# A change to a kernel

A Trainium2 kernel in raw Bass. Each change is traced through the code before it is run; then its result is given, and at the end why.

## The inputs

From the reference program:

~~~python
D_MODEL = 1024
BATCH = 1
SEQ = 256
DEPTH = 1
DEC_BATCH = 1
DEC_SEQ = 2048
PAST_LEN = 128
N_ATTN_HEADS = 4
QK_DIM = 64
V_DIM = 2 * QK_DIM
ATTN_WIDTH = N_ATTN_HEADS * V_DIM
QK_WIDTH = N_ATTN_HEADS * 2 * QK_DIM
N_FOURIER_GROUPS = 4
FOURIER_GROUP_DIM = 128
FOURIER_WIDTH = N_FOURIER_GROUPS * FOURIER_GROUP_DIM
MIX_WIDTH = ATTN_WIDTH + FOURIER_WIDTH
IN_WIDTH = 2 * QK_WIDTH + ATTN_WIDTH + FOURIER_WIDTH
D_FF = -(-8 * D_MODEL // (3 * 256)) * 256
ROPE_THETA = 10000.0
Q_BLOCK = 128
LN_EPS = 1e-5
ALPHA = (2 * DEPTH) ** 0.25
BETA = (8 * DEPTH) ** -0.25
N_MOD = 6
kernel_name = 'hymba_fnet_diffattn_deepnorm_encoder'
_drawn_inputs = setup_inputs
def setup_inputs(seed: int = 0) -> dict:
    key = jax.random.key(seed)
    ks = jax.random.split(key, 24)
    nrm = lambda k, shape, s: jax.random.normal(k, shape, jnp.float32) * s
    w_in = nrm(ks[4], (DEPTH, D_MODEL, IN_WIDTH), D_MODEL ** -0.5)
    v_scale = jnp.concatenate([jnp.ones((2 * QK_WIDTH,), jnp.float32),
                               jnp.full((ATTN_WIDTH,), BETA, jnp.float32),
                               jnp.ones((FOURIER_WIDTH,), jnp.float32)])
    w_in = w_in * v_scale
    return {
        'x_prompt': nrm(ks[0], (BATCH, SEQ, D_MODEL), 1.0),
        'x_sample': nrm(ks[1], (DEC_BATCH, DEC_SEQ, D_MODEL), 1.0),
        'c_prompt': nrm(ks[2], (BATCH, D_MODEL), 1.0),
        'c_sample': nrm(ks[3], (DEC_BATCH, D_MODEL), 1.0),
        'w_ada': nrm(ks[5], (DEPTH, D_MODEL, N_MOD * D_MODEL), 0.1 * D_MODEL ** -0.5),
        'b_ada': nrm(ks[6], (DEPTH, N_MOD * D_MODEL), 0.01),
        'w_in': w_in,
        'lambda_q1': nrm(ks[7], (DEPTH, QK_DIM), 0.1),
        'lambda_k1': nrm(ks[8], (DEPTH, QK_DIM), 0.1),
        'lambda_q2': nrm(ks[9], (DEPTH, QK_DIM), 0.1),
        'lambda_k2': nrm(ks[10], (DEPTH, QK_DIM), 0.1),
        'subln_g': 1.0 + nrm(ks[11], (DEPTH, V_DIM), 0.02),
        'w_fourier': nrm(ks[12], (DEPTH, N_FOURIER_GROUPS, FOURIER_GROUP_DIM, FOURIER_GROUP_DIM), FOURIER_GROUP_DIM ** -0.5),
        'w_out': nrm(ks[13], (DEPTH, MIX_WIDTH, D_MODEL), BETA * MIX_WIDTH ** -0.5),
        'ln1_g': 1.0 + nrm(ks[14], (DEPTH, D_MODEL), 0.02),
        'ln1_b': nrm(ks[15], (DEPTH, D_MODEL), 0.02),
        'w_gate': nrm(ks[16], (DEPTH, D_MODEL, D_FF), BETA * D_MODEL ** -0.5),
        'w_up': nrm(ks[17], (DEPTH, D_MODEL, D_FF), BETA * D_MODEL ** -0.5),
        'w_down': nrm(ks[18], (DEPTH, D_FF, D_MODEL), BETA * D_FF ** -0.5),
        'ln2_g': 1.0 + nrm(ks[19], (DEPTH, D_MODEL), 0.02),
        'ln2_b': nrm(ks[20], (DEPTH, D_MODEL), 0.02),
    }
def setup_inputs(seed=0):
    import zlib
    import numpy as np
    out = dict(_drawn_inputs(seed))
    spreads = {}
    factors = {'lambda_q1': 31.712,
     'lambda_k1': 49.64,
     'lambda_q2': 24.467,
     'lambda_k2': 38.392,
     'subln_g': 61.69,
     'ln1_g': 23.651,
     'ln1_b': 23.459,
     'ln2_g': 23.545,
     'ln2_b': 24.214,
     'w_gate': 4.852,
     'w_up': 4.733,
     'w_down': 4.731}
    for name, (base, spread) in spreads.items():
        noise = np.random.default_rng([zlib.crc32(name.encode()), seed]).standard_normal(out[name].shape)
        drawn = base * np.exp(spread * noise) if base else spread * noise
        out[name] = __import__('jax').numpy.asarray(drawn.astype(out[name].dtype))
    for name, factor in factors.items():
        out[name] = (out[name] * factor).astype(out[name].dtype)
    return out
~~~

## The kernel

This version passes the check below. Parts that the changes do not touch are left out, as marked.

~~~python
from contextlib import ExitStack
import concourse.bass as bass
from concourse import mybir
F32 = mybir.dt.float32
F32R = mybir.dt.float32r
ALU = mybir.AluOpType
ACT = mybir.ActivationFunctionType
AX_X = mybir.AxisListType.X
P = 128
D = 1024
KD = D // P
PROMPT, SAMPLE = 256, 2048
PT, ST = PROMPT // P, SAMPLE // P
NT = PT + ST
HEADS, QK, MAPS = 4, 64, 2
GROUPS = 4
WIDTH = 2048
MOD = 6 * D
FF = 2816
FT = FF // P
EPS = 1e-5
F32_MAX = 3.4028234663852886e38
ALPHA = 2 ** 0.25
LAMBDA_INIT = 0.8 - 0.6
BLOCK_TILES = 6
SH1, SC1, G1, SH2, SC2, G2 = range(6)
class Scope:
    def __init__(self, nc, ctx, tag):
        self.nc, self.ctx, self.tag = nc, ctx, tag
        self.sems = []
        ctx.callback(self.release)
    def sb(self, name, shape, dt=F32):
        return self.ctx.enter_context(self.nc.sbuf_tensor(f"{self.tag}_{name}", shape, dt))
    def ps(self, name, shape, dt=F32):
        return self.ctx.enter_context(self.nc.psum_tensor(f"{self.tag}_{name}", shape, dt))
    def sem(self, name):
        self.sems.append(self.nc.alloc_semaphore(f"{self.tag}_{name}"))
        return self.sems[-1]
    def release(self):
        if self.sems:
            self.nc.clear_and_free_semaphores(self.sems)
            self.nc.all_engine_barrier()
class Chain:
    def __init__(self, eng):
        self.eng = eng
    def step(self, ins):
        return ins
    def wait(self):
        self.eng.drain()
def over_tiles(eng, body, chains=(), per_tile=()):
    body(0, 0)
    body(1, 1)
    starts = [c.base + c.n for c in chains]
    with eng.Fori(0, (NT - 4) // 2) as j:
        for c, s, k in zip(chains, starts, per_tile):
            c.base, c.n = s + 2 * k * j, 0
        body(2 + 2 * j, 0)
        body(3 + 2 * j, 1)
        for c, k in zip(chains, per_tile):
            assert c.n == 2 * k, (c.n, k)
    for c, s, k in zip(chains, starts, per_tile):
        c.base, c.n = s + (NT - 4) * k, 0
    body(NT - 2, 0)
    body(NT - 1, 1)
def at(t, n):
    return not isinstance(t, int) or t >= n
def last(t):
    return isinstance(t, int) and t == NT - 1
# ... lines 69 to 92 stand in the diff
        RING, HALF, NCH = 4, MOD // 2, MOD // 2 // 512
        wa = s.sb("wa", [P, RING, HALF])
        c_in = s.sb("c_in", [P, KD, 2])
        c_silu = s.sb("c_silu", [P, KD, 2])
        bias = s.sb("bias", [2, MOD])
        rows = s.sb("rows", [2, MOD])
        lam_v = s.sb("lam_v", [1, 4, QK])
        lam_p = s.sb("lam_p", [1, 2, QK])
        lam_s = s.sb("lam_s", [1, 8])
        exp_work = s.sb("exp_work", [1, 4, 2])
        exp_bits = s.sb("exp_bits", [1, 2], mybir.dt.int32)
        acc = s.ps("acc", [2, NCH, 512])
        cols = s.ps("cols", [P, 32, 2])
        lamb = s.ps("lamb", [P, 512])
        in_landed, c_landed, silu_done = s.sem("in_landed"), s.sem("c_landed"), s.sem("silu_done")
        w_landed = [s.sem(f"w_landed{i}") for i in range(RING)]
        w_used, rows_done = s.sem("w_used"), s.sem("rows_done")
        cols_done = s.sem("cols_done")
        lam_diff, lamb_done, stored = s.sem("lam_diff"), s.sem("lamb_done"), s.sem("stored")
        dve_step, kept = s.sem("dve_step"), s.sem("kept")
        chunks = [(h, k) for h in range(2) for k in range(KD)]
        block = ctx.enter_context(nc.Block())
        @block.sync
        def _(sp):
            sp.dma_start(c_in[:], cT).then_inc(c_landed, 16)
            for i, (h, k) in enumerate(chunks):
                if i >= RING:
                    sp.wait_ge(w_used, i - RING + 1)
                sp.dma_start(wa[:, i % RING, :],
                             w_ada[k * P:(k + 1) * P, h * HALF:(h + 1) * HALF]).then_inc(w_landed[i % RING], 16)
                if i == 0:
                    for r in range(2):
                        sp.dma_start(bias[r:r + 1, :], b_ada).then_inc(in_landed, 16)
                    sp.dma_start(lam_v[:], lam_in).then_inc(in_landed, 16)
                    sp.dma_start(keep["ident"][:], keep["ident_in"]).then_inc(in_landed, 16)
                    sp.dma_start(keep["subln"][:], keep["subln_in"]).then_inc(in_landed, 16)
            sp.wait_ge(rows_done, 2 * NCH)
            sp.dma_start(mod_rows, rows[:]).then_inc(stored, 16)
            sp.wait_ge(stored, 16)
        @block.scalar
        def _(act):
            act.wait_ge(c_landed, 16)
            nc.scalar.activation(c_silu[:], c_in[:], ACT.Silu).then_inc(silu_done, 1)
        @block.tensor
        def _(pe):
            pe.wait_ge(silu_done, 1)
            for i, (h, k) in enumerate(chunks):
                pe.wait_ge(w_landed[i % RING], 16 * (i // RING + 1))
                if k == 0 and h:
                    pe.wait_ge(rows_done, NCH * h)
                for n in range(NCH):
                    m = nc.tensor.matmul(acc[:, n, :], c_silu[:, k, :], wa[:, i % RING, n * 512:(n + 1) * 512],
                                         start=(k == 0), stop=(k == KD - 1))
                m.then_inc(w_used, 1)
            pe.wait_ge(in_landed, 16 * 5)
            pe.wait_ge(lam_diff, 1)
            pe.wait_ge(kept, 1)
            nc.tensor.matmul(lamb[:, 0:1], keep["ones"][0:1, :], lam_s[:, 5:6], start=True, stop=True).then_inc(lamb_done, 1)
            pe.wait_ge(rows_done, 2 * NCH)
            for n in range(32):
                part = (SH1, SC1, SH2, SC2)[n // KD] * D + (n % KD) * P
                m = nc.tensor.transpose(cols[:, n, :], rows[:, part:part + P], keep["ident"][0:2, 0:2])
            m.then_inc(cols_done, 1)
        @block.vector
        def _(dve):
            chain = Chain(dve)
# ... lines 159 to 163 left out
            nc.vector.tensor_reduce(lam_s[:, 0:2], lam_p[:], AX_X, ALU.add)
            chain.wait()
            exponential(nc, dve, lam_s[:, 2:4], lam_s[:, 0:2], exp_work, exp_bits[:])
            chain.step(nc.vector.tensor_tensor(lam_s[:, 4:5], lam_s[:, 3:4], lam_s[:, 2:3], ALU.subtract))
            chain.wait()
            nc.vector.tensor_scalar(lam_s[:, 5:6], lam_s[:, 4:5], -LAMBDA_INIT, None, ALU.add).then_inc(lam_diff, 1)
            for h in range(2):
                dve.wait_ge(w_used, KD * (h + 1))
                for n in range(NCH):
                    col = slice(h * HALF + n * 512, h * HALF + (n + 1) * 512)
                    nc.vector.tensor_tensor(rows[:, col], acc[:, n, :], bias[:, col], ALU.add).then_inc(rows_done, 1)
# ... lines 175 to 185 left out
            for n in range(4):
                add = 1.0 if n % 2 else 0.0
                nc.vector.tensor_scalar(keep["mod"][:, n * KD:(n + 1) * KD, :], cols[:, n * KD:(n + 1) * KD, :],
                                        add, None, ALU.add)
def project(nc, keep, x, w_in, rope, q_d, k_d, v_d, u_d):
    with ExitStack() as ctx:
# ... lines 192 to 198 left out
        h_hi = s.sb("h_hi", [P, 2, KD, P], F32R)
        h_lo = s.sb("h_lo", [P, 2, KD, P], F32R)
# ... lines 201 to 216 left out
        hhi_done, hlo_done = s.sem("hhi_done"), s.sem("hlo_done")
# ... lines 218 to 268 left out
        def _(act):
            def split_h(t, slot):
                act.wait_ge(h_done, t + 1)
                if at(t, 2):
                    act.wait_ge(chunk_done[3], t - 1)
                nc.scalar.activation(h_hi[:, slot, :, :], h_raw[:], ACT.Copy).then_inc(hhi_done, 1)
# ... lines 275 to 279 left out
            split_h(0, 0)
# ... lines 281 to 283 left out
            def body(t, slot):
                if not last(t):
                    split_h(t + 1, 1 - slot)
# ... lines 287 to 295 left out
        def _(pool):
# ... lines 297 to 299 left out
            def split_l(t, slot):
                pool.wait_ge(hhi_done, t + 1)
                if at(t, 2):
                    pool.wait_ge(chunk_done[3], t - 1)
                nc.gpsimd.tensor_tensor(h_lo[:, slot, :, :], h_raw[:], h_hi[:, slot, :, :].bitcast(F32),
                                        ALU.subtract).then_inc(hlo_done, 1)
            rstd(0, 0)
            split_l(0, 0)
            def body(t, slot):
# ... lines 309 to 313 left out
                for c in (0, 1):
                    pool.wait_ge(turned_done, 2 * t + c + 1)
                    nc.gpsimd.tensor_tensor(out[:, 0, c * 512:(c + 1) * 512], turned[:, c, 0, :], turned[:, c, 1, :],
                                            ALU.add).then_inc(qk_out, 1)
            over_tiles(pool, body)
        @block.tensor
        def _(pe):
# ... lines 321 to 327 left out
            def products(c, k, slot):
                cols = slice(c * 512, (c + 1) * 512)
                nc.tensor.matmul(acc[:, c, :], h_hi[:, slot, k, :], w_hi[:, k, cols], start=(k == 0), stop=False)
                nc.tensor.matmul(acc[:, c, :], h_hi[:, slot, k, :], w_lo[:, k, cols], start=False, stop=False)
                return nc.tensor.matmul(acc[:, c, :], h_lo[:, slot, k, :], w_hi[:, k, cols], start=False,
# ... lines 333 to 341 left out
            def body(t, slot):
                if not last(t):
                    transposes(t + 1, 1 - slot)
                pe.wait_ge(hlo_done, t + 1)
# ... lines 346 to 366 left out
        def _(dve):
            chain = Chain(dve)
            def norm(t, slot):
# ... lines 370 to 377 left out
                nc.vector.tensor_scalar(mv[:, slot, 2:3], mv[:, slot, 1:2], EPS, None, ALU.add).then_inc(var_done, 1)
                dve.wait_ge(rstd_done, t + 1)
                nc.vector.tensor_scalar(x_n[:, slot, :], x_in[:, slot, :], mv[:, slot, 0:1], mv[:, slot, 3:4],
                                        ALU.subtract, ALU.mult).then_inc(xn_done, 1)
# ... lines 382 to 384 left out
            def modulate(t, slot):
                g = 0 if isinstance(t, int) and t < PT else 1
                dve.wait_ge(tp_done, t + 1)
                if at(t, 1):
                    dve.wait_ge(hlo_done, t)
                for k in range(KD):
                    ins = nc.vector.tensor_scalar(h_raw[:, k, :], tp[:, k, :], keep["mod"][:, KD + k, g:g + 1],
                                                  keep["mod"][:, k, g:g + 1], ALU.mult, ALU.add)
# ... lines 393 to 395 left out
            for k in range(KD):
                dve.wait_ge(w_hi_done, k + 1)
                nc.vector.tensor_tensor(w_lo[:, k, :], w_raw[:, k % 2, :], w_hi[:, k, :].bitcast(F32),
                                        ALU.subtract).then_inc(w_lo_done, 1)
# ... lines 400 to 460 left out
def attention_sample(nc, keep, q_d, k_d, v_d, att_d):
    with ExitStack() as ctx:
# ... lines 463 to 699 left out
        def _(pool):
            def split_q(m, slot):
                pool.drain()
                pool.wait_ge(qhi_done, m + 1)
                for form in range(2):
                    rows = slice(QK - form * QK, 2 * QK - form * QK)
                    m_ = nc.gpsimd.tensor_tensor(q_t[rows, slot, form, :, :], q_raw[rows, slot, :, :],
                                                 q_t[rows, slot, form, :, :].bitcast(F32), ALU.subtract)
                m_.then_inc(qsplit_done, 1)
                pool.drain()
            split_q(0, 0)
            split_q(1, 1)
            def split_w(st, i):
# ... lines 713 to 715 left out
                nc.gpsimd.tensor_tensor(w_lo[:, t.c // 2, 4 * i:4 * i + 4, cols], w_raw[:],
                                        w_hi[:, t.c // 2, 4 * i:4 * i + 4, cols].bitcast(F32),
                                        ALU.subtract).then_inc(odd_lo_done, 1)
            def step(st):
# ... lines 720 to 722 left out
                if weighing(st):
# ... lines 724 to 727 left out
                    pool.drain()
                    nc.gpsimd.tensor_tensor(e[:, b, 0, HALF:], e[:, b, 0, HALF:], e[:, b, 1, HALF:], ALU.add).then_inc(w2_done, 1)
# ... lines 730 to 737 left out
                if live and st.n in (1, 3):
# ... lines 739 to 741 left out
                    nc.gpsimd.tensor_tensor(v_lo[:, kts, :], v_raw[:, kts, :], v_hi[:, kts, :].bitcast(F32),
                                            ALU.subtract).then_inc(vlo_done, 1)
# ... lines 744 to 746 left out
        def _(dve):
            nc.vector.memset(halves[:], -0.5).then_inc(ready, 1)
            def highest(st, mp):
# ... lines 750 to 754 left out
                dve.drain()
                nc.vector.tensor_scalar(peak[:, mp, 2:3], peak[:, mp, 0:1], peak[:, mp, 1:2], -(QK ** -0.5),
                                        ALU.max, ALU.mult).then_inc(peak_done, 1)
            def split_k(st, i):
                dve.wait_ge(khi_done, 4 * st.head + i + 1)
                cols = slice(i % 2 * HALF, (i % 2 + 1) * HALF)
                nc.vector.tensor_tensor(k_t[QK:, i // 2, cols], k_raw[QK:, i // 2, cols], k_t[QK:, i // 2, cols].bitcast(F32),
                                        ALU.subtract).then_inc(klo_done, 1)
            def split_w(st, i):
# ... lines 764 to 766 left out
                nc.vector.tensor_tensor(w_lo[:, t.c // 2, 4 * i:4 * i + 4, cols], ring[:, 0, :, :],
                                        w_hi[:, t.c // 2, 4 * i:4 * i + 4, cols].bitcast(F32),
                                        ALU.subtract).then_inc(ring_read[0], 1)
            def step(st):
# ... lines 771 to 781 left out
                if weighing(st):
# ... lines 783 to 785 left out
                    nc.vector.tensor_tensor(total[:, t.c, :], sums[:, r, 0, :], sums[:, r, 1, :], ALU.add)
                    dve.drain()
                    nc.vector.reciprocal(ratio[:, 2:3], total[:, t.c, 1:2])
                    dve.drain()
# ... lines 790 to 802 left out
                if weighing(st):
                    dve.drain()
                    nc.vector.scalar_tensor_tensor(e[:, t.c, 0, 0:HALF], e[:, t.c, 1, 0:HALF], ratio[:, r:r + 1],
                                                   e[:, t.c, 0, 0:HALF], ALU.mult, ALU.add).then_inc(w_done, 1)
                if turning(st):
                    split_w(st, 2)
                if st.odd and 5 <= (st.N if st.known else 5):
                    p, slot = st.half - 2, (st.c - 5) // 2 % 2
                    if not live:
                        dve.drain()
# ... lines 813 to 816 left out
                    nc.vector.scalar_tensor_tensor(var[:, 0, :], o[:, slot, 2 * P:2 * P + 2], 1.0 / P, var[:, 1, :],
                                                   ALU.mult, ALU.add)
                    dve.drain()
                    nc.vector.tensor_scalar(var[:, 2, :], var[:, 0, :], 1e-30, None, ALU.max).then_inc(var_done, 1)
                if not st.odd and 4 <= (st.N if st.known else 4) and not (st.known and st.N > LAST + 2):
# ... lines 822 to 824 left out
                    dve.drain()
# ... lines 826 to 836 left out
def attention_prompt(nc, keep, q_d, k_d, v_d, att_d):
    with ExitStack() as ctx:
# ... lines 839 to 941 left out
        def _(dve):
            nc.vector.memset(halves[:], -0.5)
            dve.wait_ge(hi_done, 1)
            nc.vector.tensor_tensor(k_t[QK:], k_raw[QK:], k_t[QK:].bitcast(F32), ALU.subtract).then_inc(lo_done, 1)
            dve.wait_ge(hi_done, 2)
            nc.vector.tensor_tensor(q_t[QK:, 0], q_raw[QK:], q_t[QK:, 0].bitcast(F32), ALU.subtract)
            nc.vector.tensor_tensor(q_t[:QK, 1], q_raw[:QK], q_t[:QK, 1].bitcast(F32), ALU.subtract).then_inc(lo_done, 1)
            dve.wait_ge(hi_done, 3)
            nc.vector.tensor_tensor(v_lo[:], v_raw[:], v_hi[:].bitcast(F32), ALU.subtract).then_inc(lo_done, 1)
# ... lines 951 to 953 left out
            dve.drain()
# ... lines 955 to 958 left out
            dve.drain()
# ... lines 960 to 963 left out
            dve.drain()
            for u in range(U):
                nc.vector.scalar_tensor_tensor(e[:, u, 0, :], e[:, u, 1, :], ratio[:, 1, u:u + 1], e[:, u, 0, :],
                                               ALU.mult, ALU.add).then_inc(w_done, 1)
            for h in range(HEADS):
                dve.wait_ge(whi_done, h + 1)
                nc.vector.tensor_tensor(w_lo[:, h, :, :].rearrange("p t q -> p (t q)"), bank[:, h, :],
                                        w_hi[:, h, :, :].rearrange("p t q -> p (t q)").bitcast(F32), ALU.subtract).then_inc(wlo_done, 1)
# ... lines 972 to 975 left out
            nc.vector.scalar_tensor_tensor(var[:, 2, :], bank[:, 0, 0:U], 1.0 / P, var[:, 1, :], ALU.mult, ALU.add)
            dve.drain()
# ... lines 978 to 987 left out
def fourier_sample(nc, keep, u_d, w_f, chan, tab_s, four_d):
    with ExitStack() as ctx:
        s = Scope(nc, ctx, "fou")
        HT = ST // 2
# ... lines 992 to 1018 left out
        steps = [(par, tr, k) for par in range(2) for tr in range(2) for k in range(HT)]
        block = ctx.enter_context(nc.Block())
        @block.sync
        def _(sp):
# ... lines 1023 to 1030 left out
            for i, (par, tr, k) in enumerate(steps):
# ... lines 1032 to 1041 left out
        def _(pe):
# ... lines 1043 to 1047 left out
            for i, (par, tr, k) in enumerate(steps):
# ... lines 1049 to 1082 left out
        def _(act):
# ... lines 1084 to 1092 left out
            for i, (par, tr, k) in enumerate(steps):
# ... lines 1094 to 1097 left out
                if i + 1 < len(steps):
# ... lines 1099 to 1110 left out
        def _(dve):
            dve.wait_ge(chan_done, 1)
            for tr in range(2):
                dve.wait_ge(chi_done, tr + 1)
                nc.vector.tensor_tensor(chan_lo[:, tr, :], bank[:, tr, :], chan_hi[:, tr, :].bitcast(F32),
                                        ALU.subtract).then_inc(clo_done, 1)
            def split_tab(i):
                dve.wait_ge(thi_done, i + 1)
                nc.vector.tensor_tensor(tab_lo[:, i % 2, :], tab_raw[:, i % 2, :], tab_hi[:, i % 2, :].bitcast(F32),
                                        ALU.subtract).then_inc(tlo_done, 1)
            split_tab(0)
            for i, (par, tr, k) in enumerate(steps):
                if tr == 0:
                    if par == 0:
                        dve.wait_ge(u_landed[k], 32)
                        nc.vector.tensor_tensor(fold[:, k, :], u_raw[:, k, :], u_raw[:, k + HT, :], ALU.add).then_inc(fold_done, 1)
                    else:
                        nc.vector.tensor_tensor(u_raw[:, k, :], u_raw[:, k, :], u_raw[:, k + HT, :],
                                                ALU.subtract).then_inc(fold_done, 1)
                    src = fold if par == 0 else u_raw
                    dve.wait_ge(fhi_done, par * HT + k + 1)
                    nc.vector.tensor_tensor(fold_lo[:, par, k, :], src[:, k, :], fold_hi[:, par, k, :].bitcast(F32),
                                            ALU.subtract).then_inc(flo_done, 1)
                if i + 1 < len(steps):
                    split_tab(i + 1)
                if k == HT - 1:
                    for g in range(GROUPS):
                        dve.wait_ge(shi_done, 8 * par + 4 * tr + g + 1)
                        nc.vector.tensor_tensor(sum_lo[:, tr, g, :], bank[:, 4 * tr + g, :],
                                                sum_hi[:, tr, g, :].bitcast(F32), ALU.subtract).then_inc(slo_done, 1)
                    if tr == 1:
                        for g in range(GROUPS):
# ... lines 1143 to 1147 left out
                            if par == 0:
                                nc.vector.tensor_copy(out[:, 0:1], d[:, 0:1])
                                nc.vector.tensor_tensor(out[:, 2:SAMPLE // 2:2], d[:, 1:H], mirror[:, 1:H], ALU.subtract)
                                nc.vector.tensor_tensor(out[:, SAMPLE - 2:SAMPLE // 2:-2], d[:, 1:H], mirror[:, 1:H],
                                                        ALU.add).then_inc(combined, 1)
                            else:
                                nc.vector.tensor_tensor(out[:, 1:SAMPLE // 2:2], d, mirror, ALU.subtract)
                                nc.vector.tensor_tensor(out[:, SAMPLE - 1:SAMPLE // 2:-2], d, mirror,
                                                        ALU.add).then_inc(combined, 1)
# ... lines 1157 to 1159 left out
def fourier_prompt(nc, keep, u_d, w_f, chan, tab_p, four_d):
    with ExitStack() as ctx:
# ... lines 1162 to 1228 left out
        def _(dve):
            for n, (lo, raw, hi) in enumerate(((u_lo, u_raw, u_hi), (tab_lo, tab_raw, tab_hi))):
                dve.wait_ge(hi_done, n + 1)
                nc.vector.tensor_tensor(lo[:], raw[:], hi[:].bitcast(F32), ALU.subtract).then_inc(lo_done, 1)
            dve.wait_ge(hi_done, 3)
            nc.vector.tensor_tensor(chan_lo[:], bank[:, 0:2, :], chan_hi[:].bitcast(F32), ALU.subtract).then_inc(lo_done, 1)
            for g in range(GROUPS):
                dve.wait_ge(shi_done, g + 1)
                nc.vector.tensor_tensor(sum_lo[:, g, :], bank[:, 4 + g, :], sum_hi[:, g, :].bitcast(F32),
                                        ALU.subtract).then_inc(slo_done, 1)
# ... lines 1239 to 1253 left out
def mix_out(nc, keep, x, att_d, four_d, w_out, mod_rows, ln_g, ln_b, x1_d, h2_d):
    with ExitStack() as ctx:
# ... lines 1256 to 1354 left out
        def _(pool):
            def split(t, slot):
# ... lines 1357 to 1359 left out
                nc.gpsimd.tensor_tensor(m_lo[:, slot, :, :], m_raw[:, slot, :, :], m_hi[:, slot, :, :].bitcast(F32),
                                        ALU.subtract).then_inc(mlo_done, 1)
            split(0, 0)
            def step(t, slot, pair):
# ... lines 1364 to 1373 left out
                if within(t, 0):
# ... lines 1375 to 1381 left out
                    pool.drain()
                    nc.gpsimd.tensor_tensor(x1[:, slot, :], x1[:, slot, :], norm_b[:], ALU.add).then_inc(x1_done, 1)
# ... lines 1384 to 1412 left out
        def _(dve):
            for k in range(KD):
                dve.wait_ge(w_hi_done, k + 1)
                nc.vector.tensor_tensor(w_lo[:, k, :], w_raw[:, k % 2, :], w_hi[:, k, :].bitcast(F32),
                                        ALU.subtract).then_inc(w_lo_done, 1)
            dve.wait_ge(row_landed, 64)
            nc.vector.tensor_scalar(gate[:], gate[:], 1.0, None, ALU.add)
            dve.drain()
            def variance(stage, slot, src, done):
                for i in range(2):
                    nc.vector.bn_stats(stats[:, stage, i, :], src[:, slot, i * 512:(i + 1) * 512])
                dve.drain()
                nc.vector.bn_aggr(mv[:, stage, slot, 0:2], stats[:, stage, :, :])
                dve.drain()
                nc.vector.tensor_scalar(mv[:, stage, slot, 2:3], mv[:, stage, slot, 1:2], EPS, None, ALU.add).then_inc(done, 1)
            def normalise(stage, slot, dst, src):
                return nc.vector.tensor_scalar(dst[:, slot, :], src[:, slot, :], mv[:, stage, slot, 0:1],
                                               mv[:, stage, slot, 3:4], ALU.subtract, ALU.mult)
            def step(t, slot, pair):
                here = within(t, 0)
                before = within(back(t, 1), 0)
                if here:
# ... lines 1435 to 1440 left out
                    dve.drain()
                    dve.wait_ge(x_landed[slot], 16 * (pair + 1))
                    nc.vector.scalar_tensor_tensor(res[:, slot, :], x_in[:, slot, :], ALPHA, res[:, slot, :],
                                                   ALU.mult, ALU.add).then_inc(summed, 1)
                    dve.drain()
# ... lines 1446 to 1458 left out
def ffn(nc, keep, h2_d, x1_d, w_gu, w_dn, mod_rows, ln_g, ln_b, y):
    with ExitStack() as ctx:
        s = Scope(nc, ctx, "ffn")
        BLOCKS, TILES, PARTS = NT // BLOCK_TILES, BLOCK_TILES, FT // 2
        HALF = TILES * P // 2
        BANKS = 2 * TILES
# ... lines 1465 to 1467 left out
        h_in = s.sb("h_in", [P, 2, KD, P])
        h_hi = s.sb("h_hi", [P, KD, TILES * P], F32R)
        h_lo = s.sb("h_lo", [P, KD, TILES * P], F32R)
        sil = s.sb("sil", [P, 2, HALF])
        a_raw = s.sb("a_raw", [P, 2, HALF])
        a_hi = s.sb("a_hi", [P, 2, TILES * P], F32R)
        a_lo = s.sb("a_lo", [P, 2, TILES * P], F32R)
        total = s.sb("total", [P, TILES, D])
# ... lines 1476 to 1487 left out
        hhi_done, hlo_done, row_landed = s.sem("hhi_done"), s.sem("hlo_done"), s.sem("row_landed")
# ... lines 1489 to 1500 left out
        def parts(eng, step):
            for b in range(BLOCKS):
                step(b, 0, PARTS * b)
                with eng.Fori(1, PARTS - 1) as part:
                    step(b, part, PARTS * b + part)
                step(b, PARTS - 1, PARTS * (b + 1) - 1)
        def is_part(part, n):
            return isinstance(part, int) and part == n
        def is_last(b, part):
            return b == BLOCKS - 1 and is_part(part, PARTS - 1)
# ... lines 1511 to 1513 left out
        def _(sp):
            def weights(part, i):
                src = w_dn[part] if i == 2 else w_gu.rearrange("(t i) p c -> t i p c", i=2)[part][i]
# ... lines 1517 to 1519 left out
            def hidden(T):
                if T >= 2:
                    sp.wait_ge(hlo_done, T - 1)
                sp.dma_start(h_in[:, T % 2, :, :], h2_d[T].rearrange("p (k q) -> p k q", k=KD)).then_inc(h_landed[T % 2], 16)
            def residual(T):
                if T >= 4:
                    sp.wait_ge(y_stored[T % 4], 16 * (T // 4))
                sp.dma_start(out[:, T % 4, :], x1_d[T]).then_inc(x1_landed[T % 4], 16)
            def finish(b):
                for T in range(TILES * b, TILES * (b + 1)):
                    sp.wait_ge(y_done, T + 1)
                    sp.dma_start(y[T], out[:, T % 4, :]).then_inc(y_stored[T % 4], 16)
                    if T + 4 < TILES * (b + 1):
                        residual(T + 4)
# ... lines 1534 to 1537 left out
            for T in range(2, TILES):
# ... lines 1539 to 1544 left out
            def step(b, part, G):
                if b < BLOCKS - 1 and is_part(part, PARTS - 1):
                    hidden(TILES * (b + 1))
                    hidden(TILES * (b + 1) + 1)
                if is_part(part, PARTS - 1):
                    for T in range(TILES * b, TILES * b + 4):
                        residual(T)
                if not is_last(b, part):
                    for i in range(3):
                        sp.wait_ge(wlo_done[i], G + 1)
                        weights(0 if is_part(part, PARTS - 1) else part + 1, i)
                if b and is_part(part, 0):
                    finish(b - 1)
                if is_part(part, PARTS - 1) and b < BLOCKS - 1:
                    for T in range(TILES * (b + 1) + 2, TILES * (b + 2)):
                        hidden(T)
            parts(sp, step)
            finish(BLOCKS - 1)
# ... lines 1563 to 1565 left out
        def _(act):
# ... lines 1567 to 1574 left out
            def split_h(b):
                for j in range(TILES):
                    T = TILES * b + j
                    act.wait_ge(h_landed[T % 2], 16 * (T // 2 + 1))
                    if b and j == 0:
                        act.wait_ge(u_done[1], 2 * PARTS * b)
                    nc.scalar.activation(h_hi[:, :, j * P:(j + 1) * P], h_in[:, T % 2, :, :], ACT.Copy).then_inc(hhi_done, 1)
# ... lines 1582 to 1586 left out
            split_w(0, 0)
            split_h(0)
            split_w(1, 0)
            def step(b, part, G):
                split_w(2, G)
                for i in range(2):
                    U = 2 * G + i
                    for c in range(2):
                        act.wait_ge(g_done[c], U + 1)
                        if i or begun(G):
                            act.wait_ge(prod_done[c], U)
                        nc.scalar.activation(sil[:, c, :], gu[:, c, 0, 0:HALF], ACT.Silu).then_inc(silu_done[c], 1)
                        if b and is_part(part, 0) and 2 * i + c < 3:
                            for j in range(2):
                                normalise(TILES * (b - 1) + 2 * (2 * i + c) + j)
                        act.wait_ge(prod_done[c], U + 1)
                        if i == 0 and c == 0 and begun(G):
                            act.wait_ge(dn_done, BANKS * G)
                        nc.scalar.activation(a_hi[:, i, c * HALF:(c + 1) * HALF], a_raw[:, c, :], ACT.Copy).then_inc(ahi_done[c], 1)
                    if not is_last(b, part):
                        split_w(i, G + 1)
                if is_part(part, PARTS - 1) and b < BLOCKS - 1:
                    split_h(b + 1)
            parts(act, step)
            for T in range(NT - TILES, NT):
                normalise(T)
        @block.gpsimd
        def _(pool):
            def split_w(i, G):
                pool.wait_ge(whi_done[i], G + 1)
                nc.gpsimd.tensor_tensor(w_lo[:, i, :], w_raw[:, i, :], w_hi[:, i, :].bitcast(F32), ALU.subtract).then_inc(wlo_done[i], 1)
            def rstd(T):
                slot = T % 4
                pool.wait_ge(var_done, T + 1)
                nc.gpsimd.tensor_tensor(mv[:, slot, 3:4], mv[:, slot, 2:3], keep["minus_half"][:], ALU.pow)
                pool.drain()
                nc.gpsimd.tensor_tensor(mv[:, slot, 5:6], mv[:, slot, 4:5], mv[:, slot, 3:4], ALU.mult).then_inc(rstd_done, 1)
            def scale(T):
                pool.wait_ge(normed, T + 1)
                nc.gpsimd.tensor_tensor(out[:, T % 4, :], out[:, T % 4, :], norm_g[:], ALU.mult).then_inc(scaled, 1)
            split_w(0, 0)
            split_w(1, 0)
            pool.wait_ge(row_landed, 64)
            def step(b, part, G):
                tail = TILES * (b - 1) if b and is_part(part, 0) else None
                if tail is None:
                    split_w(2, G)
                for n in range(4):
                    i, c = n // 2, n % 2
                    if tail is not None and n < 3:
                        rstd(tail + 2 * n)
                        rstd(tail + 2 * n + 1)
                        scale(tail + 2 * n)
                    pool.wait_ge(ahi_done[c], 2 * G + i + 1)
                    tokens = slice(c * HALF, (c + 1) * HALF)
                    nc.gpsimd.tensor_tensor(a_lo[:, i, tokens], a_raw[:, c, :], a_hi[:, i, tokens].bitcast(F32),
                                            ALU.subtract).then_inc(alo_done[c], 1)
                    if tail is not None:
                        if n < 3:
                            scale(tail + 2 * n + 1)
                        if n == 0:
                            split_w(2, G)
                        if n == 2:
                            split_w(0, G + 1)
                        if n == 3:
# ... lines 1652 to 1657 stand in the diff
                if T + 1 < NT:
                    rstd(T + 1)
                scale(T)
        @block.tensor
        def _(pe):
            def step(b, part, G):
                for i in range(2):
                    U = 2 * G + i
                    pe.wait_ge(wlo_done[i], G + 1)
                    for c in range(2):
                        if is_part(part, 0) and i == 0:
                            pe.wait_ge(hlo_done, TILES * b + TILES // 2 * (c + 1))
                        if i or begun(G):
                            pe.wait_ge(prod_done[c], U)
                        tokens = slice(c * HALF, (c + 1) * HALF)
                        for which, done in ((0, g_done), (1, u_done)):
                            dst = gu[:, c, which, 0:HALF]
                            for k in range(KD):
                                cols = slice((which * KD + k) * P, (which * KD + k + 1) * P)
                                nc.tensor.matmul(dst, w_hi[:, i, cols], h_hi[:, k, tokens], start=(k == 0), stop=False)
                                nc.tensor.matmul(dst, w_hi[:, i, cols], h_lo[:, k, tokens], start=False, stop=False)
                                m = nc.tensor.matmul(dst, w_lo[:, i, cols], h_hi[:, k, tokens], start=False, stop=(k == KD - 1))
                            m.then_inc(done[c], 1)
                pe.wait_ge(wlo_done[2], G + 1)
                for m_ in range(BANKS):
                    if m_ == 0:
                        pe.wait_ge(alo_done[0], 2 * G + 2)
                    if m_ == BANKS // 2:
                        pe.wait_ge(alo_done[1], 2 * G + 2)
                    if m_ >= 4 or begun(G):
                        pe.wait_ge(added, BANKS * G + m_ - 3)
                    dst = dn[:, m_ % 4, :]
                    tokens = slice(m_ // 2 * P, (m_ // 2 + 1) * P)
                    for i in range(2):
                        cols = slice(i * D + m_ % 2 * 512, i * D + (m_ % 2 + 1) * 512)
                        nc.tensor.matmul(dst, a_hi[:, i, tokens], w_hi[:, 2, cols], start=(i == 0), stop=False)
                        nc.tensor.matmul(dst, a_hi[:, i, tokens], w_lo[:, 2, cols], start=False, stop=False)
                        m = nc.tensor.matmul(dst, a_lo[:, i, tokens], w_hi[:, 2, cols], start=False, stop=(i == 1))
                    m.then_inc(dn_done, 1)
# ... lines 1697 to 1707 stand in the diff
                dve.drain()
                dve.wait_ge(x1_landed[slot], 16 * (T // 4 + 1))
                nc.vector.scalar_tensor_tensor(out[:, slot, :], out[:, slot, :], ALPHA, tile, ALU.mult, ALU.add)
                dve.drain()
                for i in range(2):
                    nc.vector.bn_stats(stats[:, i, :], out[:, slot, i * 512:(i + 1) * 512])
                dve.drain()
                nc.vector.bn_aggr(mv[:, slot, 0:2], stats[:])
                dve.drain()
                nc.vector.tensor_scalar(mv[:, slot, 4:5], mv[:, slot, 0:1], -1.0, None, ALU.mult)
                nc.vector.tensor_scalar(mv[:, slot, 2:3], mv[:, slot, 1:2], EPS, None, ALU.add).then_inc(var_done, 1)
# ... lines 1719 to 1734 stand in the diff
                    dve.wait_ge(silu_done[c], 2 * G + i + 1)
                    if i or begun(G):
                        dve.wait_ge(alo_done[c], 2 * G + i)
                    nc.vector.tensor_tensor(a_raw[:, c, :], sil[:, c, :], gu[:, c, 1, 0:HALF], ALU.mult).then_inc(prod_done[c], 1)
                    if tail is not None and n < 3:
                        for j in (2 * n, 2 * n + 1):
                            if j + 2 < TILES:
                                residual(tail + j + 2)
                            shift(tail + j)
                dve.drain()
                for m in range(BANKS):
                    dve.wait_ge(dn_done, BANKS * G + m + 1)
                    dst = total[:, m // 2, m % 2 * 512:(m % 2 + 1) * 512]
                    if is_part(part, 0):
# ... lines 1749 to 1756 stand in the diff
                        if m // 2 >= 2:
                            shift(TILES * b + m // 2 - 2)
            parts(dve, step)
            shift(NT - 2)
            shift(NT - 1)
def layer(nc, debug, a):
    def scratch(name, shape):
        kind = "ExternalOutput" if debug else "Internal"
        return nc.dram_tensor(name, shape, F32, kind=kind).ap()
    tiles = HEADS * NT
    mod_rows = scratch("scr_mod_rows", [2, MOD])
    q_d, k_d = (scratch("scr_" + n, [tiles // 2, P, 2 * P]) for n in ("q_d", "k_d"))
    v_d = scratch("scr_v_d", [tiles, P, P])
    u_d = scratch("scr_u_d", [NT, P, 512])
    att_d = scratch("scr_att_d", [tiles // 2, P, 2 * P])
    four_d = scratch("scr_four_d", [GROUPS, P, NT * P])
    x1_d = scratch("scr_x1_d", [NT, P, D])
    h2_d = scratch("scr_h2_d", [NT, P, KD * P])
    with ExitStack() as ctx:
        s = Scope(nc, ctx, "keep")
        keep = {
            "ident": s.sb("ident", [P, P]), "ones": s.sb("ones", [P, P]), "minus_half": s.sb("minus_half", [P, 1]),
            "mod": s.sb("mod", [P, 32, 2]), "neg_lam": s.sb("neg_lam", [P, 4]), "lam_scale": s.sb("lam_scale", [P, 1]),
            "subln": s.sb("subln", [P, 1]), "subln_g": s.sb("subln_g", [P, 1]),
            "ident_in": a["ident"], "subln_in": a["subln_g"],
        }
        modulation(nc, keep, a["cT"], a["w_ada"], a["b_ada"], mod_rows, a["lam"])
        project(nc, keep, a["x"], a["w_in"], a["rope"], q_d, k_d, v_d, u_d)
        attention_sample(nc, keep, q_d, k_d, v_d, att_d)
        attention_prompt(nc, keep, q_d, k_d, v_d, att_d)
        fourier_sample(nc, keep, u_d, a["w_f"], a["chan"], a["tab_s"], four_d)
        fourier_prompt(nc, keep, u_d, a["w_f"], a["chan"], a["tab_p"], four_d)
        mix_out(nc, keep, a["x"], att_d, four_d, a["w_out"], mod_rows, a["ln1_g"], a["ln1_b"], x1_d, h2_d)
        ffn(nc, keep, h2_d, x1_d, a["w_gu"], a["w_dn"], mod_rows, a["ln2_g"], a["ln2_b"], a["y"])
def constants():
    import numpy as np
    inv = np.float32(10000.0) ** (-np.arange(0, QK, 2, dtype=np.float32) / np.float32(QK))
    rope = np.zeros((NT, P, 2, QK), np.float32)
    for first, n in ((0, PT), (PT, ST)):
        ang = np.arange(n * P, dtype=np.float32)[:, None] * inv[None, :]
        c, s = np.cos(ang), np.sin(ang)
        rope[first:first + n, :, 0] = np.concatenate([c, c], 1).reshape(n, P, QK)
        rope[first:first + n, :, 1] = np.concatenate([-s, s], 1).reshape(n, P, QK)
    n = np.arange(SAMPLE // 2)
    tab_s = np.zeros((2, 2, SAMPLE // 2, SAMPLE // 4), np.float32)
    for par in range(2):
        turn = 2 * np.pi * (np.outer(n, 2 * np.arange(SAMPLE // 4) + par) % SAMPLE) / SAMPLE
        tab_s[par, 0], tab_s[par, 1] = np.cos(turn) / (SAMPLE * P) ** 0.5, np.sin(turn) / (SAMPLE * P) ** 0.5
    tab_s[0, 1, :, 0] = (1 - 2 * (n % 2)) / (SAMPLE * P) ** 0.5
    m = np.arange(PROMPT)
    turn = 2 * np.pi * (np.outer(m, m) % PROMPT) / PROMPT
    tab_p = np.concatenate([np.cos(turn), -np.sin(turn)], 1).astype(np.float32) / np.float32((PROMPT * P) ** 0.5)
    c = np.arange(P)
    turn = 2 * np.pi * (np.outer(c, c) % P) / P
    chan = np.stack([np.cos(turn), np.sin(turn)]).astype(np.float32)
    return {"rope": rope, "ident": np.eye(P, dtype=np.float32), "chan": chan,
            "tab_s": tab_s.reshape(2, 2, ST // 2, P, SAMPLE // 4), "tab_p": tab_p.reshape(PT, P, 2 * PROMPT)}
DEBUG = True
def kernel(**inputs):
    import numpy as np
    import concourse.bacc as bacc
    from concourse.bass_utils import run_bass_kernel_spmd
    i = {k: np.asarray(v) for k, v in inputs.items()}
    arrays = {
        "x": np.concatenate([i["x_prompt"][0], i["x_sample"][0]]).reshape(NT, P, D),
# ... lines 1822 to 1840 left out
~~~

## The check

Each version is built for the chip and then run in the instruction-level simulator with its race detector on. The run must end, and the outputs must be finite and agree with the reference within bounds. A version can fail by a data race, a semaphore race, a deadlock, NaN or inf, wrong values, a read of memory that it has not written, or a refusal by the build. The simulator fills memory that was never written with NaN and refuses most reads of bytes that still belong to an earlier tile.

## Change 1, to the kernel above

~~~diff
--- before.py
+++ after.py
@@ -69,24 +69,25 @@
 def exponential(nc, dve, out, x, work, bits):
     clamped, n, r, q = (work[:, i, :] for i in range(4))
     nearest = 1.5 * 2 ** 23
-    def chained(*steps):
-        for one in steps:
-            one()
-            dve.drain()
     v = nc.vector
-    chained(
-        lambda: v.tensor_scalar(clamped, x, -87.0, 89.0, ALU.max, ALU.min),
-        lambda: v.tensor_scalar(q, clamped, 1.4426950408889634, nearest, ALU.mult, ALU.add),
-        lambda: v.tensor_scalar(n, q, -nearest, None, ALU.add),
-        lambda: v.scalar_tensor_tensor(r, n, -0.693359375, clamped, ALU.mult, ALU.add),
-        lambda: v.scalar_tensor_tensor(clamped, n, 2.12194440e-4, r, ALU.mult, ALU.add),
-        lambda: v.tensor_scalar(q, clamped, 1.9875691500e-4, None, ALU.mult))
+    v.tensor_scalar(clamped, x, -87.0, 89.0, ALU.max, ALU.min)
+    dve.drain()
+    v.tensor_scalar(q, clamped, 1.4426950408889634, nearest, ALU.mult, ALU.add)
+    dve.drain()
+    v.tensor_scalar(n, q, -nearest, None, ALU.add)
+    dve.drain()
+    v.scalar_tensor_tensor(q, n, -0.693359375, clamped, ALU.mult, ALU.add)
+    dve.drain()
+    v.scalar_tensor_tensor(r, n, 2.12194440e-4, q, ALU.mult, ALU.add)
+    v.tensor_scalar(bits, n, 127.0, 2.0 ** 23, ALU.add, ALU.mult)
+    dve.drain()
+    v.tensor_scalar(q, r, 1.9875691500e-4, None, ALU.mult)
+    dve.drain()
     for c in (1.3981999507e-3, 8.3334519073e-3, 4.1665795894e-2, 1.6666665459e-1, 5.0000001201e-1, 1.0):
-        v.scalar_tensor_tensor(q, q, c, clamped, ALU.add, ALU.mult)
+        v.scalar_tensor_tensor(q, q, c, r, ALU.add, ALU.mult)
         dve.drain()
-    chained(
-        lambda: v.tensor_scalar(bits, n, 127.0, 2.0 ** 23, ALU.add, ALU.mult),
-        lambda: v.scalar_tensor_tensor(out, q, 1.0, bits.bitcast(F32), ALU.add, ALU.mult))
+    v.scalar_tensor_tensor(out, q, 1.0, bits.bitcast(F32), ALU.add, ALU.mult)
+    dve.drain()
 def modulation(nc, keep, cT, w_ada, b_ada, mod_rows, lam_in):
     with ExitStack() as ctx:
         s = Scope(nc, ctx, "mod")
@@ -1652,6 +1653,13 @@
                             split_w(1, G + 1)
                     elif c and not is_last(b, part):
                         split_w(i, G + 1)
+                if is_part(part, PARTS - 1) and b < BLOCKS - 1:
+                    for j in range(TILES):
+                        T = TILES * (b + 1) + j
+                        pool.wait_ge(hhi_done, T + 1)
+                        nc.gpsimd.tensor_tensor(h_lo[:, :, j * P:(j + 1) * P], h_in[:, T % 2, :, :],
+                                                h_hi[:, :, j * P:(j + 1) * P].bitcast(F32),
+                                                ALU.subtract).then_inc(hlo_done, 1)
             parts(pool, step)
             rstd(NT - TILES)
             for T in range(NT - TILES, NT):
@@ -1697,11 +1705,6 @@
             parts(pe, step)
         @block.vector
         def _(dve):
-            def split_h(T):
-                dve.wait_ge(hhi_done, T + 1)
-                j = T % TILES
-                nc.vector.tensor_tensor(h_lo[:, :, j * P:(j + 1) * P], h_in[:, T % 2, :, :],
-                                        h_hi[:, :, j * P:(j + 1) * P].bitcast(F32), ALU.subtract).then_inc(hlo_done, 1)
             def residual(T):
                 slot, tile = T % 4, total[:, T % TILES, :]
                 nc.vector.tensor_tensor(tile, tile, gate2[:, 0 if T < PT else 1, :], ALU.mult)
@@ -1719,16 +1722,14 @@
             def shift(T):
                 dve.wait_ge(scaled, T + 1)
                 nc.vector.tensor_tensor(out[:, T % 4, :], out[:, T % 4, :], norm_b[:], ALU.add).then_inc(y_done, 1)
-            for T in range(TILES):
-                split_h(T)
+            for j in range(TILES):
+                dve.wait_ge(hhi_done, j + 1)
+                nc.vector.tensor_tensor(h_lo[:, :, j * P:(j + 1) * P], h_in[:, j % 2, :, :],
+                                        h_hi[:, :, j * P:(j + 1) * P].bitcast(F32), ALU.subtract).then_inc(hlo_done, 1)
             dve.wait_ge(row_landed, 64)
             nc.vector.tensor_scalar(gate2[:], gate2[:], 1.0, None, ALU.add)
             def step(b, part, G):
                 tail = TILES * (b - 1) if b and is_part(part, 0) else None
-                if tail is not None:
-                    dve.drain()
-                    residual(tail)
-                    residual(tail + 1)
                 for n in range(4):
                     i, c = n // 2, n % 2
                     dve.wait_ge(u_done[c], 2 * G + i + 1)
@@ -1749,8 +1750,9 @@
                         nc.vector.tensor_copy(dst, dn[:, m % 4, :]).then_inc(added, 1)
                     else:
                         nc.vector.tensor_tensor(dst, dst, dn[:, m % 4, :], ALU.add).then_inc(added, 1)
-                    if m % 2 and is_part(part, PARTS - 1) and b < BLOCKS - 1:
-                        split_h(TILES * (b + 1) + m // 2)
+                    if m in (3, 7) and is_part(part, PARTS - 1) and b < BLOCKS - 1:
+                        dve.drain()
+                        residual(TILES * b + m // 4)
                     if m % 2 and is_last(b, part):
                         dve.drain()
                         residual(TILES * b + m // 2)
~~~

### Trace

1. The hunks in order.
- `exponential`: inlines the drained steps. The reduced argument now lives in `r`, `q` holds the intermediate, and `bits` is computed beside `r`.
- Pool `step` in `ffn`: at the last part of blocks 0 and 1, adds six subtractions into `h_lo`. They read `h_in` and `h_hi`, wait on `hhi_done` and increment `hlo_done`.
- DVE: removes the `split_h` helper.
- DVE prologue: tiles 0 to 5 are split inline. The tail's `dve.drain()`, `residual(tail)` and `residual(tail + 1)` at part 0 go.
- DVE `m` loop: the split of the next block goes. At `m in (3, 7)` of the last part, a drain and `residual(TILES * b + m // 4)` come in.

2. `exponential` by hand. `clamped`, `q` and `n` are each followed by a drain. `scalar_tensor_tensor(q, n, -0.693359375, clamped, ...)` overwrites `q` after its reader drained. Next `r = n * 2.1e-4 + q`, then `bits` from `n`. These two have disjoint outputs and only share the read of `n`. A drain follows. `q = r * c` overwrites `q` after that drain. The six Horner steps use `r`, the same value that `clamped` held before. The final operation reads `q` and `bits`, both drained, and a drain protects the read of `lam_s[:, 2:4]`. The arithmetic is identical operation for operation.

3. Constants: `FT` = 22, `PARTS` = 11, `BLOCKS` = 3, `TILES` = 6, `BANKS` = 12. The new pool code runs at G = 10 (T = 6..11) and G = 21 (T = 12..17). `parts` passes the last part as a Python integer, so `is_part` is true there, outside the `Fori`.

4. Can the pool overwrite `h_lo` while TensorE still reads block 0? For T = 6 the pool waits `hhi_done` at 7. The activation that makes it 7 is behind `act.wait_ge(u_done[1], 2 * PARTS * b)` with b = 1, so 22, the last up product of block 0 in column half 1. The Trainium skill's tensor engine page states that matmuls complete in program order, so half 0 and every earlier product are done too. For block 2 the value is 44. The wait on the `hhi_done` increment carries that order to the pool.

5. `h_in` reuse. `hidden(T)` waits `hlo_done` at T - 1, so `hidden(8)` waits for 7, tile 6's subtraction, before refilling slot 0. That subtraction itself follows the activation's read of the slot. Tile 7 gives 8 for `hidden(9)`. Every refill is behind both readers.

6. `hlo_done` now has two producers. DVE makes 1 to 6, the pool 7 to 18. Could the pool's seventh arrive before DVE's sixth? The seventh needs `hhi_done` 7, hence `u_done[1]` 22, hence TensorE passing `hlo_done` at `TILES * 0 + 3 * 2` = 6. So no wait at 6 or below can be met by a pool increment in place of a DVE one. Block 1 waits are 9 and 12, block 2 waits 15 and 18. The counts match.

7. Operands of the new instruction: `h_lo[:, :, j * P:(j + 1) * P]` is [128, 8, 128], and `h_in[:, T % 2, :, :]` and the `h_hi` slice have the same shape. All are SBUF, so GpSimd's lack of a PSUM port is not touched. The F32R output with a bitcast F32 input is the form of the pool's `a_lo` instruction. Partition ranges are equal, so each Q7 core stays on its own partitions. `h_hi` is rewritten for block 2 only after u products that waited for the pool's `hlo_done`.

8. Does the pool's stop at the end of G = 10 close a cycle? Before it, the pool has done `split_w(2, 10)`, all four `alo_done` increments and `split_w(0/1, 11)`. TensorE can therefore finish its down products given `added`, which DVE supplies. Act finishes its step using `prod_done`, then enters `split_h(1)`. SP at this step first issues `hidden(6)` and `hidden(7)` (waits 5 and 6, met), then the `x1` loads, then weights behind `wlo_done[i]` at 11, which the pool has made. It then reaches `hidden(8)`, wait 7: tile 6 is landed, act makes `hhi_done` 7, the pool makes `hlo_done` 7. The alternation runs through tile 11. `split_w(2, 11)` by act comes after `split_h(1)`, and the pool's counterpart comes in the tail at n = 0. No arrow returns to an unfinished pool item. Act's own waits in lines 1567 to 1574 are not printed, and the change does not edit them.

9. DVE's early residuals, block 0. At m = 3, `total` tile 0 (m = 0, 1) is complete and `dve.drain()` precedes `residual(0)`. At m = 7, tile 1 (m = 2, 3) is complete, and `residual(1)` follows a drain. Each waits `x1_landed[slot]` at 16. SP loads tiles 0 to 3 in this same last part without waiting on anything from the DVE's `m` loop. In block 1, `residual(6)` uses slot 2 and needs 32. SP's load waits `y_stored[2]` at 16, issued by `finish(0)` during part 0 of block 1. T = 9 needs `y_stored[1]` at 32, tiles 1 and 5, also from `finish(0)`. Neither is later than the last part. While DVE waits here, TensorE stalls on `added`, but the `x1` load does not need TensorE's down products.

10. The removed tail drain. It used to separate the last part's `total` writes from `residual`. Same-engine read-after-write is not safe by itself on DVE, so each tile needs another drain or a covering wait. Tiles 2 and 3 are written at m = 4..7, and the m = 7 drain comes after the m = 7 add. Tiles 4 and 5 are written at m = 8..11. Their reads come at n = 1 of the next step, after the drains inside `residual(2)` and `residual(3)` at n = 0. `gate2` was written before the drain that precedes the `m` loop. The new block 2 copies into `total` come after all of these, past another drain.

11. `stats`, `mv` and `out` reuse. `bn_aggr` is followed by a drain before any later `bn_stats`. For T = 6, `mv` slot 2 was used by tile 2. DVE writes it only after the `x1_landed` wait, which goes back through `y_stored`, `y_done` and `shift(2)` to `scaled`, thus to normalisation and `rstd`. Tiles 0 and 1 in block 0 have no earlier user. The same chain protects `out`. `var_done` still rises in order: 1, 2 at the block end, then 3, 4 at n = 0 and 5, 6 at n = 1. The pool's `rstd(0)` and `rstd(1)` at n = 0 find 2 already made.

12. Tail at G = 11: DVE n = 0 runs residuals 2 and 3 and shifts 0 and 1. At n = 1 `residual(4)` needs its load, which waits `y_stored[0]`. SP gets to `finish(0)` after `wlo_done[2]` reaches 12, which the pool makes at n = 0 through `split_w(2, G)`. `y_done` 1 comes from DVE's `shift(0)` at n = 0, ahead of `residual(4)`. At n = 2 only shifts 4 and 5 remain. The last block keeps its own drained residuals at odd `m`, and the `m in (3, 7)` branch is excluded by `b < BLOCKS - 1`.

13. No fault was found. The riskiest new access is the pool's write of `h_lo` for the next block, closed by `act.wait_ge(u_done[1], 2 * PARTS * b)` ahead of `hhi_done`. Second is the missing tail drain, closed by the drain at m = 7 and those within `residual`. The forecast is that the version should pass. The remaining doubt lies in the unprinted act and SP lines.

Verdict before the run: it passes the check (chance of passing: 93 in 100).

### Result

The version passed the check.

## Why change 1 passed

A near version failed with a data race:

~~~text
RaceCondition: Single-core race (core 0)
READ(mod_lam_s) without proper synchronization with prior op WRITE(mod_lam_s) which is DVE instruction #18, but this READ is only synchronized with DVE instructions through #17.
Prior Instruction I-280 : DVE TensorScalarPtr out=[dt.float32@mod_lam_s_set+2:[[8, 1], [1, 2]]] in=[dt.float32@mod_exp_work_set+6:[[8, 1], [1, 2]], 1, dt.float32@mod_exp_bits_set:[[2, 1], [1, 2]]] op0=AluOpType.add reverse0=False op1=AluOpType.mult reverse1=False apply_transpose=False is_tensor_scalar_addr=False is_scalar_tensor_tensor=True is_tensor_tensor_scan=False negate_second_output=False 
[cut]
~~~

From that version to this one:

~~~diff
--- before.py
+++ after.py
@@ -88,4 +88,5 @@
         dve.drain()
     v.scalar_tensor_tensor(out, q, 1.0, bits.bitcast(F32), ALU.add, ALU.mult)
+    dve.drain()
 def modulation(nc, keep, cT, w_ada, b_ada, mod_rows, lam_in):
     with ExitStack() as ctx:
~~~

The easiest place to break is the rewritten `exponential`. Its last instruction writes `out`, which the caller binds to `lam_s[:, 2:4]`. The next printed DVE instruction reads `lam_s[:, 3:4]` and `lam_s[:, 2:3]` with `ALU.subtract`, and the caller has no `chain.wait()` between the call and that read. The order therefore rests on the final `dve.drain()` inside `exponential`.

The near version lacks only that line. Its message names DVE #18, a write to `mod_lam_s_set+2` of two elements, taking `exp_work`, the constant 1 and `exp_bits` with add then mult. That matches `v.scalar_tensor_tensor(out, q, 1.0, bits.bitcast(F32), ...)`. The reader was synchronised only through #17. The message text is cut before the reader, so the subtraction is the likely one.

The message reports the missing order, and the Trainium skill's vector engine page states the rule behind it: program order on DVE does not make a same-engine read-after-write safe. In the passing kernel before the change, the `dve.drain()` in `chained` followed the same write.

In `ffn`, the pool's writes of `h_lo` stay behind `act.wait_ge(u_done[1], 2 * PARTS * b)`. The moved residuals read `total` after the drains at `m in (3, 7)`.

The trace in hindsight. The forecast was right. Step 2 decided it: it names the final drain as what protects the read of `lam_s[:, 2:4]`, the line whose absence made the near version race. Step 13 nevertheless ranks `h_lo` and the tail drain as the riskiest places and does not list this drain.

The recount agrees: `u_done[1]` at 22 and 44, `hlo_done` waits 9, 12, 15 and 18, `x1_landed[2]` at 32, and `y_stored[1]` at 32 for tile 9.

Step 8 left act's unprinted lines open, and step 13 repeats that doubt with SP's. The pass settles the `ffn` order for the simulator's check only; a chip was not run.

To carry over. When a helper that drains after every step is unrolled by hand on the Vector engine, check that a drain still follows its last write if the caller reads the result in its next instruction without a wait of its own.
